# A change to a kernel

A Trainium2 kernel in Tile for eight cores. Each change is traced through the code before it is run; then its result is given, and at the end why.

## The inputs

From the reference program:

~~~python
D_MODEL = 1024
BATCH = 1
SEQ = 512
DEPTH = 2
HEAD_DIM = 64
SB_HEADS = 8
SB_WIDTH = SB_HEADS * HEAD_DIM
CONV_CH = 512
CONV_WIDTH = 3
ATT_HEADS = 16
KV_HEADS = 4
GQA_REP = ATT_HEADS // KV_HEADS
ATT_WIDTH = ATT_HEADS * HEAD_DIM
KV_WIDTH = KV_HEADS * HEAD_DIM
IDX_HEADS = 8
IDX_DIM = 64
TOPK_MAX = 256
REL_BUCKETS = 32
REL_MAX_DIST = 128
FFN_HIDDEN = ((-(-8 * D_MODEL // 3) + 255) // 256) * 256
QBLOCK = 128
EPS = 1e-6
N_EVEN = (DEPTH + 1) // 2
N_ODD = DEPTH // 2
EVEN_IN = 3 * SB_WIDTH + 3 * CONV_CH
ODD_IN = ATT_WIDTH + 2 * KV_WIDTH + IDX_HEADS * IDX_DIM + IDX_DIM + IDX_HEADS
kernel_name = "hybrid_stickbreak_shortconv_dsa_block"
_drawn_inputs = setup_float32
def setup_float32(seed: int = 0) -> dict:
    key = jax.random.key(0)
    ks = jax.random.split(key, 14)
    f32 = jnp.float32
    nrm = lambda k, shape, fan_in: jax.random.normal(k, shape, f32) * fan_in ** -0.5
    return {
        'x': jax.random.normal(ks[0], (BATCH, SEQ, D_MODEL), f32),
        'norm_mix': 1.0 + 0.01 * jax.random.normal(ks[1], (DEPTH, D_MODEL), f32),
        'norm_ffn': 1.0 + 0.01 * jax.random.normal(ks[2], (DEPTH, D_MODEL), f32),
        'ev_w_in': nrm(ks[3], (N_EVEN, D_MODEL, EVEN_IN), D_MODEL),
        'ev_conv_w': nrm(ks[4], (N_EVEN, CONV_WIDTH, CONV_CH), CONV_WIDTH),
        'ev_w_out': nrm(ks[5], (N_EVEN, SB_WIDTH + CONV_CH, D_MODEL), SB_WIDTH + CONV_CH),
        'od_w_in': nrm(ks[6], (N_ODD, D_MODEL, ODD_IN), D_MODEL),
        'od_q_gain': 1.0 + 0.01 * jax.random.normal(ks[7], (N_ODD, HEAD_DIM), f32),
        'od_k_gain': 1.0 + 0.01 * jax.random.normal(ks[8], (N_ODD, HEAD_DIM), f32),
        'od_w_out': nrm(ks[9], (N_ODD, ATT_WIDTH, D_MODEL), ATT_WIDTH),
        'rel_bias': 0.5 * jax.random.normal(ks[10], (REL_BUCKETS, ATT_HEADS), f32),
        'ffn_w_gate': nrm(ks[11], (DEPTH, D_MODEL, FFN_HIDDEN), D_MODEL),
        'ffn_w_up': nrm(ks[12], (DEPTH, D_MODEL, FFN_HIDDEN), D_MODEL),
        'ffn_w_down': nrm(ks[13], (DEPTH, FFN_HIDDEN, D_MODEL), FFN_HIDDEN),
    }
def setup_float32(seed=0):
    import zlib
    import numpy as np
    out = dict(_drawn_inputs(seed))
    spreads = {}
    factors = {'norm_mix': 3.191,
     'norm_ffn': 12.887,
     'od_q_gain': 48.44,
     'od_k_gain': 54.881,
     'rel_bias': 8.0}
    for name, (base, spread) in spreads.items():
        noise = np.random.default_rng([zlib.crc32(name.encode()), seed]).standard_normal(out[name].shape)
        drawn = base * np.exp(spread * noise) if base else spread * noise
        out[name] = __import__('jax').numpy.asarray(drawn.astype(out[name].dtype))
    for name, factor in factors.items():
        out[name] = (out[name] * factor).astype(out[name].dtype)
    return out
def setup_inputs():
    return {k: jnp.asarray(v).astype(jnp.bfloat16) for k, v in setup_float32(0).items()}
~~~

## The kernel

This version passes the check below. Parts that the changes do not touch are left out, as marked.

~~~python
import math
import numpy as np
import ml_dtypes
from contextlib import ExitStack
import concourse.bass as bass
from concourse import mybir
AF = mybir.ActivationFunctionType
ALU = mybir.AluOpType
AX = mybir.AxisListType
BF = mybir.dt.bfloat16
F16 = mybir.dt.float16
F32 = mybir.dt.float32
G = [list(range(8))]
CORE = ("core_a", "core_b", "hbm")
NEG = -1.0e30
EPS = 1e-6
ROUNDS = 7
HEADS = [(gp * 8 + r, gp * 8 + 4 + r) for gp in range(2) for r in range(4)]
LNEXP = "natural_log_exp_and_others"
def input_shard_spec():
    return {
        "ev_conv_w": (None, None, CORE),
        "ffn_w_gate": (None, None, CORE),
        "ffn_w_up": (None, None, CORE),
        "ffn_w_down": (None, CORE, None),
    }
def _bucket_of(dist):
    d = np.maximum(dist, 1).astype(np.float32)
    large = 16 + (np.log(d / np.float32(16)) / np.float32(math.log(8.0)) * np.float32(16)).astype(np.int32)
    large = np.minimum(large, 31)
    return np.where(dist < 16, dist, large)
def _consts():
    i = np.arange(128)
    same = (i[:, None] % 64) == (i[None, :] % 64)
# ... lines 35 to 52 left out
    same = ((i[:, None] % 64) == (i[None, :] % 64)).astype(float)
# ... lines 54 to 64 left out
def kernel(tc, ins, outs):
# ... lines 66 to 77 left out
    with es:
        W = es.enter_context(tc.sbuf_pool(name="w", bufs=1))
        A = es.enter_context(tc.sbuf_pool(name="a", bufs=1))
        P = es.enter_context(tc.psum_pool(name="p", bufs=1))
        D = es.enter_context(tc.tile_pool(name="d", bufs=1, space=bass.MemoryType.DRAM))
        pid = nc.sync.partition_id()
        def ps(tag, shape=None, dt=F32):
            return P.tile(shape or [128, 512], dt, name="ps_" + tag, tag=tag)
        def sb(name, shape, dt=BF, tag=None):
            return A.tile(shape, dt, name=name, tag=tag or name)
        def fit(name, tag, cap, shape, dt=BF):
            t = A.tile([128, cap], dt, name=name, tag=tag)
            n = math.prod(shape[1:])
            ap = t[0:shape[0], 0:n]
            if len(shape) == 3:
                ap = ap.rearrange("p (a b) -> p a b", a=shape[1])
            elif len(shape) == 4:
                ap = ap.rearrange("p (a b c) -> p a b c", a=shape[1], b=shape[2])
            return ap
        pin = tc.keep_in_program_order
        def pin_pool():
            sends = [i for i in nc.cur_bb.bb.instructions if "RemoteDMA" in type(i).__name__]
            if len(sends) > 1:
                tc.add_manual_dep(sends[-1], sends[-2].name,
                                  mybir.DependencyInfo(mybir.DependencyClass.NoSync, mybir.DependencyReason.DATA), reason="send order")
        def coll(o, i, **kw):
            with tc.collective(replica_groups=G, shared_outs=[o], sems=1) as cc:
                inc = cc.remote_dma_broadcast_einops(o, i, remote_sem=cc.sems[0], **kw)
                cc.wait_inc(cc.sems[0], inc, acquire=[o])
        tc.keep_in_program_order(nc.scalar.preload_act_table_set(LNEXP))
        xn = [fit(f"xn{i}", f"og{i}", 1024, [128, 1024]) for i in range(4)]
        ident_t = W.tile([128, 128], BF, name="ident")
        nc.gpsimd.dma_start(out=ident_t[:], in_=ident_d[:, :])
        ident = ident_t[:]
        gsrc = W.tile([32, 128], BF, name="gsrc")
        nc.scalar.dma_start(out=gsrc[0:16, :], in_=ins["norm_mix"].rearrange("l (k p) -> (l k) p", p=128))
        nc.scalar.dma_start(out=gsrc[16:32, :], in_=ins["norm_ffn"].rearrange("l (k p) -> (l k) p", p=128))
        for t in range(4):
            nc.sync.dma_start(out=xn[t][:], in_=x[0, t * 128:(t + 1) * 128, :])
        w0 = W.tile([128, 4096], BF, name="w0", tag="bias")[:, 0:3072].rearrange("p (k s c) -> p k s c", k=8, s=6)
        win = ins["ev_w_in"]
        for slot, sec in ((0, 0), (1, 3), (2, 1), (3, 4), (4, 2), (5, 5)):
            nc.sync.dma_start(
                out=w0[:, :, slot, :],
                in_=win[0, :, bass.ds(pid * 64 + sec * 512, 64)].rearrange("(k p) c -> p k c", p=128))
        C = W.tile([128, 2304], BF, name="C")
        nc.sync.dma_start(out=C[:, 0:384], in_=cst_d[:, 0:384])
        tri, m8, cmask, ones, block, anti, pairT, same, pairn = (C[:, 128 * k:128 * (k + 1)] for k in range(9))
        carry = C[:, 2176:2304]
        sel = C[:, 1152:2176].rearrange("p (h c m) -> p h c m", h=2, c=4)
        cw = W.tile([128, 3], BF, name="cw")
        xo = A.tile([128, 1024], BF, name="xo", tag="qs")[0:64]
        for c in range(4):
            nc.sync.dma_start(out=xo[16 * c:16 * c + 16, :], in_=x[0, bass.ds(pid * 16 + 128 * c, 16), :])
        nc.sync.dma_start(out=C[:, 384:1152], in_=cst_d[:, 384:1152])
        wo0 = W.tile([128, 8, 1024], BF, name="wo0", tag="wo")
        for hf in range(2):
            for q4 in range(4):
                nc.sync.dma_start(out=wo0[hf * 64:(hf + 1) * 64, 2 * q4:2 * q4 + 2, :],
                                  in_=ins["ev_w_out"][0, hf * 512 + q4 * 128:hf * 512 + (q4 + 1) * 128, :].rearrange("(c p) n -> p c n", p=64))
        wg = W.tile([128, 8, 384], BF, name="wg")
        wu = W.tile([128, 8, 384], BF, name="wu")
        wd = W.tile([128, 3, 1024], BF, name="wd")
# ... lines 141 to 143 left out
        def load_up(l, ks=range(4)):
            for k in ks:
                for t_, nm in ((wg, "ffn_w_gate"), (wu, "ffn_w_up")):
                    nc.sync.dma_start(out=t_[:, 2 * k:2 * k + 2, 0:352], in_=ins[nm][l, k * 256:(k + 1) * 256, :].rearrange("(k p) c -> p k c", p=128))
        def load_down(l):
            for k in range(2):
                nc.sync.dma_start(out=wd[:, k, :], in_=ins["ffn_w_down"][l, k * 128:(k + 1) * 128, :])
            nc.sync.dma_start(out=wd[0:96, 2, :], in_=ins["ffn_w_down"][l, 256:352, :])
        cm = W.tile([64, 512], BF, name="cm")
        for c in range(4):
            nc.sync.dma_start(out=cm[16 * c:16 * c + 16, :], in_=causal_d[bass.ds(pid * 16 + 128 * c, 16), :])
        load_up(0, (0, 1))
        cstf = W.tile([128, 258 + 3 * ROUNDS], F32, name="cstf")
        qkg = W.tile([128, 2], BF, name="qkg")
        rb = W.tile([32, 16], BF, name="rb")
        oh = W.tile([32, 512], BF, name="oh")
# ... lines 160 to 166 left out
        w1 = W.tile([128, 8, 2120], BF, name="w1")
        wid = W.tile([128, 8, 2, 64], BF, name="wid")
        gate_d = D.tile([8, 64], BF, name="gate_d")
        def after(n, ap, keep=lambda i: i):
            g = keep(nc.sync.dma_start(out=gate_d[n:n + 1, 0:ap.shape[1]], in_=ap))
            return tc.issue_after(g.ins)
        epsb = W.tile([128, 1], F32, name="epsb")
        nc.vector.memset(epsb[:], EPS)
        warm = W.tile([128, 512], BF, name="warm")
        nc.vector.memset(warm[:], 0.0)
        def warmup(n, lhsT=None, rhs=None, tag="t1"):
            pw_ = ps(tag)
            for _ in range(n):
                nc.tensor.matmul(pw_[:] if lhsT is None else pw_[0:lhsT.shape[1], :], lhsT if lhsT is not None else warm[:, 0:128], rhs if rhs is not None else warm[:], start=True, stop=True)
        mm = lambda *a, **k: pin(nc.tensor.matmul(*a, **k))
        act = lambda *a, **k: pin(nc.scalar.activation(*a, **k))
        dve = nc.vector
        ss = A.tile([128, 4], F32, name="ss")
        lnv = A.tile([128, 4], F32, name="lnv")
        rs = A.tile([128, 4], F32, name="rs")
        ptb = [[ps("z%d" % (2 * h + k), [128, 4, 256], BF) for k in range(2)] for h in range(2)]
        xTh = [A.tile([128, 8, 256], BF, name=f"xT{h}", tag=("xT", "xTb")[h]) for h in range(2)]
        pw0 = ps("t1")
        def square(t, eng):
            junk = sb("junk%d" % (t % 2), [128, 1024], BF, tag=("hl", "hr")[t % 2])
            if eng == 0:
                act(junk[:], xn[t][:], AF.Square, accum_out=ss[:, t:t + 1])
            else:
                pin(dve.scalar_tensor_tensor(out=junk[:], in0=xn[t][:], scalar=1.0, in1=xn[t][:],
                                             op0=ALU.mult, op1=ALU.mult, accum_out=ss[:, t:t + 1]))
        def fill0(n):
            for _ in range(n):
                mm(pw0[:], warm[:, 0:128], warm[:], start=True, stop=True)
        def turn_x(t):
            h, o = divmod(t, 2)
            for kt in range(8):
                pin(nc.tensor.transpose(ptb[h][kt // 4][:, kt % 4, o * 128:(o + 1) * 128], xn[t][:, kt * 128:(kt + 1) * 128], ident))
        def copy_x(h, kt, eng):
            src, g = ptb[h][kt // 4][:, kt % 4, :], gT[:, kt:kt + 1]
            if eng == 0:
                act(xTh[h][:, kt, :], src, AF.Copy, scale=g)
            else:
                pin(dve.tensor_scalar_mul(xTh[h][:, kt, :], src, g))
        fill0(6)
# ... lines 211 to 213 left out
        gT = W.tile([128, 32], F32, name="gT")
# ... lines 215 to 217 left out
        rhi = A.tile([128, 4], BF, name="rhi")
        rlo = A.tile([128, 4], BF, name="rlo")
        R = sb("R", [128, 512], F32, tag="x1")
        half = lambda h: slice(256 * h, 256 * h + 256)
        def row_scale(h):
            c_ = slice(2 * h, 2 * h + 2)
            act(lnv[:, c_], ss[:, c_], AF.Ln, bias=epsb[:], scale=1.0 / 1024)
            act(rs[:, c_], lnv[:, c_], AF.Exp, scale=-0.5)
        def split_scale(h):
            c_ = slice(2 * h, 2 * h + 2)
            pin(dve.tensor_copy(rhi[:, c_], rs[:, c_]))
            pin(dve.tensor_tensor(out=rlo[:, c_], in0=rs[:, c_], in1=rhi[:, c_], op=ALU.subtract))
        def spread_scale(h):
            pR = ps("z0", [128, 256])
            for t in range(2):
                for k, r_ in enumerate((rhi, rlo)):
                    mm(pR[:, t * 128:(t + 1) * 128], r_[:, 2 * h + t:2 * h + t + 1].to_broadcast([128, 128]), ident, start=k == 0, stop=k == 1)
            return pR
        kts = (4, 5, 6, 7, 0, 1, 2, 3)
        def proj(pp, slots, h, part=slice(0, 8)):
            for kt in kts[part]:
                mm(pp, w0[:, kt, slots, :], xTh[h][:, kt, :], start=kt == kts[0], stop=kt == kts[-1])
# ... lines 240 to 242 left out
        for kt in range(8):
            copy_x(0, kt, 0 if kt < 4 else 1)
        row_scale(0)
        square(2, 0)
# ... lines 247 to 253 left out
        pA0 = ps("b0", [128, 256])
        proj(pA0[:], slice(0, 2), 0)
        pR = spread_scale(0)
        square(3, 0)
        row_scale(1)
        act(R[:, half(0)], pR[:], AF.Copy)
        pA1 = ps("z3", [128, 256])
        proj(pA1[:], slice(0, 2), 1, slice(0, 4))
        pB0 = ps("b1", [128, 256])
        proj(pB0[:], slice(2, 4), 0)
        proj(pA1[:], slice(0, 2), 1, slice(4, 8))
        AT = A.tile([128, 512], BF, name="AT")
        BT = A.tile([128, 512], BF, name="BT")
        CV = A.tile([128, 512], BF, name="CV", tag="catR")
        gg = A.tile([128, 512], BF, name="gg")
        yy = fit("yy", "fsum0", 512, [128, 512], F32)
        cwf = A.tile([128, 3], F32, name="cwf")
        h_ = slice(64, 128)
        def scaled(dst, src, h):
            pin(dve.tensor_tensor(out=dst[:, half(h)], in0=src[:], in1=R[:, half(h)], op=ALU.mult))
        def gate(h):
            pin(dve.tensor_tensor(out=gg[h_, half(h)], in0=BT[h_, half(h)], in1=CV[h_, half(h)], op=ALU.mult))
        def conv0(h):
            if h:
                act(yy[h_, half(h)], gg[h_, half(h)], AF.Copy, scale=cwf[h_, 2:3])
            else:
                pin(dve.tensor_scalar_mul(yy[h_, half(h)], gg[h_, half(h)], cwf[h_, 2:3]))
        def conv(h, eng):
            a, b = 256 * h, 256 * h + 256
            for k in (1, 2):
                a_ = max(a, k)
                pin(dve.scalar_tensor_tensor(out=yy[h_, a_:b], in0=gg[h_, a_ - k:b - k], scalar=cwf[h_, 2 - k:3 - k], in1=yy[h_, a_:b], op0=ALU.mult, op1=ALU.add))
            pin(eng.tensor_tensor(out=cat4[h_, 2 * h:2 * h + 2], in0=own(AT[h_])[:, 2 * h:2 * h + 2], in1=own(yy[h_])[:, 2 * h:2 * h + 2], op=ALU.mult))
        cat = A.tile([128, 512], BF, name="cat")
        own = lambda ap: ap.rearrange("p (c s f) -> p c s f", c=4, s=8)
        cat4 = cat[:].rearrange("p (s c f) -> p c s f", s=8, c=4)
        split_scale(1)
# ... lines 291 to 293 left out
        pB1 = ps("z2", [128, 256])
        proj(pB1[:], slice(2, 4), 1)
        pC0 = ps("t0", [128, 256])
        proj(pC0[:], slice(4, 6), 0, slice(0, 4))
        act(R[:, half(1)], pR[:], AF.Copy)
        pin(nc.scalar.preload_act_table(AF.Softplus))
# ... lines 300 to 314 left out
        pin(dve.tensor_tensor(out=later[1][:], in0=spt[2][:, 128:256], in1=spt[3][:], op=ALU.add))
        pin(dve.tensor_tensor(out=later[0][:, 0:128], in0=spt[1][:, 128:256], in1=spt[2][:, 0:128], op=ALU.add))
        pin(dve.tensor_tensor(out=later[0][:, 128:256], in0=spt[1][:, 256:384], in1=later[1][:], op=ALU.add))
        proj(pC0[:], slice(4, 6), 0, slice(4, 8))
        scaled(CV, pC0, 0)
        gate(0)
        conv0(0)
        pC1 = ps("b1", [128, 256])
        proj(pC1[:], slice(4, 6), 1)
        scaled(CV, pC1, 1)
        gate(1)
        wts = {}
        for b in (3, 2, 1, 0):
            if b == 0:
# ... lines 329 to 331 left out
                vS0 = A.tile([128, 4, 64], BF, name="vS0")
# ... lines 333 to 354 left out
        xoT = A.tile([128, 8, 64], BF, name="xoT")
        pin(dve.tensor_copy(xoT[:], pxo[:]))
        ebf = W.tile([16, 1024], BF, name="ebf")
# ... lines 358 to 360 left out
        ed = D.tile([16, 1024], BF, name="ed")
# ... lines 362 to 364 left out
        catR = A.tile([128, 8, 64], BF, name="catR")
        coll(catR[:], cat[:].rearrange("p (s f) -> p s f", s=8), rearrange="R p S f -> S p R f")
        warmup(1, lhsT=cat[:, 0:128], tag="z1")
        def count(rows):
            return len(range(64)[rows])
        class Norm:
            def __init__(self, gcol, name):
                self.gcol, self.name = gcol, name
                self.pn = ps("t1", [128, 64])
                self.xg = sb("xg", [128, 8, 64], F32)
                self.sq = sb("sq", [128, 8, 64], BF)
            def feed(self, xt, kts=(0, 8), rows=slice(0, 64), mm=True, gain=True):
                (a, b) = kts
                pin(nc.scalar.activation(self.sq[:, a:b, rows], xt[:, a:b, rows], AF.Square))
                if mm:
                    self.sums(kts, rows)
                if gain:
                    self.gain(xt, kts, rows)
            def gain(self, xt, kts=(0, 8), rows=slice(0, 64), eng=None, to=None):
                (a, b) = kts
                pin((eng or nc.vector).tensor_tensor(out=(self.xg if to is None else to)[:, a:b, rows], in0=xt[:, a:b, rows],
                                            in1=gT[:, self.gcol + a:self.gcol + b].unsqueeze(2).to_broadcast([128, b - a, rows.stop - rows.start]), op=ALU.mult))
            def sums(self, kts, rows):
                for kt in range(*kts):
                    self.last = nc.tensor.matmul(self.pn[:, rows], ones, self.sq[:, kt, rows], start=kt == 0, stop=kt == 7, skip_group_check=True)
                    pin(self.last)
            def rstd(self, parts=(slice(0, 64),), k=0):
                if k == 0:
                    self.l = sb("nl", [128, 64], F32)
                    self.r = sb("nr", [128, 64], F32)
                rows = parts[k]
                nc.scalar.activation(self.l[:, rows], self.pn[:, rows], AF.Ln, bias=epsb[:], scale=1.0 / 1024)
                return nc.scalar.activation(self.r[:, rows], self.l[:, rows], AF.Exp, scale=-0.5)
            def apply(self, h, kts=(0, 8), rows=slice(0, 64)):
                (a, b) = kts
                return nc.vector.tensor_tensor(out=h, in0=self.xg[:, a:b, rows],
                                        in1=self.r[:, rows].unsqueeze(1).to_broadcast([128, b - a, count(rows)]), op=ALU.mult)
        def out_proj(w_, a_, tags, xres, xout, gcol, name, parts, RC, l):
            spans = ((0, 4), (4, 7), (7, 8))
            def stages(hs, send, spread_r):
                nm = Norm(gcol, name)
                first = [i for i, r in enumerate(RC) if parts[0].start <= r.start < parts[0].stop]
                def project(k, j):
                    a, b = spans[j]
                    po = ps(tags[k][j], [128, b - a, 32])
                    for ct in range(a, b):
                        for c in range(8):
                            pin(nc.tensor.matmul(po[:, ct - a, :], w_()[:, c, ct * 128:(ct + 1) * 128], a_(k, c), start=c == 0, stop=c == 7))
                    return po
                def residual(k, j, po):
                    a, b = spans[j]
                    pin(nc.vector.tensor_tensor(out=xout[:, a:b, parts[k]], in0=po[:], in1=xres[:, a:b, parts[k]], op=ALU.add))
                    nm.feed(xout, kts=spans[j], rows=parts[k], gain=False, mm=False)
                def raw(a, b):
                    pin(nc.vector.tensor_tensor(out=hs[0][:, a:b, :], in0=xout[:, a:b, RC[0]],
                                                in1=gT[:, gcol + a:gcol + b].unsqueeze(2).to_broadcast([128, b - a, count(RC[0])]), op=ALU.mult))
                for j in range(3):
                    residual(0, j, project(0, j))
                    if j != 1:
                        raw(*((0, 4), (), (4, 8))[j])
                        send(0, j // 2)
                for i in first[1:]:
                    nm.gain(xout, rows=RC[i])
                po = project(1, 0)
                nm.sums((0, 8), parts[0])
                pin(nm.rstd(parts, 0))
                residual(1, 0, po)
                for i in first[1:]:
                    pin(nm.apply(hs[i][:], rows=RC[i]))
                    send(i)
                spread_r(nm.r[:, RC[0]])
                if l == 0:
                    with after(6, hs[1][0:1, 0, 0:12]):
                        load_down(0)
                for j in (1, 2):
                    residual(1, j, project(1, j))
                def late():
                    nm.sums((0, 8), parts[1])
                    nm.gain(xout, rows=parts[1])
                    pin(nm.rstd(parts, 1))
                    pin(nc.scalar.preload_act_table(AF.Silu))
                    for i in range(len(RC)):
                        if i not in first:
                            pin(nm.apply(hs[i][:], rows=RC[i]))
                            send(i)
                    if l == 0:
                        with after(1, hs[-1][0:1, 0, 0:12]):
                            nc.sync.dma_start(out=cstf[:], in_=cstf_d[:, :])
                            for k in range(4):
                                nc.sync.dma_start(out=w1[:, 2 * k:2 * k + 2, 1536:2120], in_=w1v[:, 2 * k:2 * k + 2, 1536:2120])
                            nc.sync.dma_start(out=ed[:], in_=ebf[:])
                return late
            return stages
        x1 = A.tile([128, 8, 64], F32, name="x1")
        def ffn(RC, l, stages, more, back, steps, sems, outs_):
            NR = len(RC)
            hs = [fit(f"hs{l}_{i}", f"hs{i}", 160, [128, 8, count(rows)]) for i, rows in enumerate(RC)]
            halls = [fit(f"hall{l}_{i}", f"hall{i}", 1280, [128, 8, 8 * count(rows)] if i else [128, 2, 8, 4 * count(rows)]) for i, rows in enumerate(RC)]
            n0 = count(RC[0])
            rall = A.tile([128, 8, n0], F32, name=f"rall{l}")
            with tc.collective(replica_groups=G, shared_outs=[t[:] for t in halls] + outs_ + [rall[:]], sems=NR + sems + 2) as cc:
                def spread_r(r):
                    inc = cc.remote_dma_broadcast_einops(rall[:], r, remote_sem=cc.sems[NR + sems], repeat="R p f -> S p R f")
                    pin_pool()
                    cc.wait_inc(cc.sems[NR + sems], inc, acquire=[rall[:]])
                def send(i, k=None):
                    to, src = (halls[i], hs[i]) if i else (halls[0][:, k], hs[0][:, 4 * k:4 * k + 4, :])
                    sem = cc.sems[NR + sems + 1 if k else i]
                    inc = cc.remote_dma_broadcast_einops(to, src.rearrange("p k f -> p (k f)"), remote_sem=sem, repeat="R p f -> S p R f")
                    pin_pool()
                    cc.wait_inc(sem, inc, acquire=[to])
                late = stages(hs, send, spread_r)
                hds = {}
                def front(i):
                    n = count(RC[i])
                    pg = ps(("b0", "z0")[i % 2], [128, 3, 8 * n])
                    pu = ps(("b1", "z1")[i % 2], [128, 3, 8 * n])
                    for m in range(3):
                        for pp, w_ in ((pg, wg), (pu, wu)):
                            for kt in range(8):
                                pin(nc.tensor.matmul(pp[:, m, :], w_[:, kt, m * 128:(m + 1) * 128], halls[i][:, :, kt * n:(kt + 1) * n] if i else halls[0][:, kt // 4, :, kt % 4 * n:(kt % 4 + 1) * n], start=kt == 0, stop=kt == 7))
                        if i == 0 and m == 0:
                            late()
                            more(cc, halls)
                    sg = fit(f"sgl{l}_{i}", f"sg{i % 2}", 480, [128, 3, 8 * n], F32)
                    if i == 0:
                        scale = rall[:].rearrange("p r f -> p (r f)").unsqueeze(1).to_broadcast([128, 3, 8 * n])
                        pin(nc.vector.tensor_tensor(out=sg[:], in0=pg[:], in1=scale, op=ALU.mult))
                        pin(nc.scalar.activation(sg[:], sg[:], AF.Silu))
                        pin(nc.gpsimd.tensor_tensor(out=sg[:], in0=sg[:], in1=scale, op=ALU.mult))
                    else:
                        pin(nc.scalar.activation(sg[:], pg[:], AF.Silu))
                    hd = fit(f"hid{l}_{i}", f"hid{i % 2}", 480, [128, 3, 8 * n])
                    pin(nc.vector.tensor_tensor(out=hd[:], in0=pu[:], in1=sg[:], op=ALU.mult))
                    hds[i] = hd
                for step, i in steps:
                    if step == "front":
                        front(i)
                    elif step == "back":
                        back(cc, i, hds[i])
                    else:
                        step(cc, i)
        def down(part, hd, n, tags, act_only=False):
            per = 1024 // (8 * n) // 2
            per = min(per, 8 // len(tags)) if len(tags) > 2 else per
            ct = k = 0
            while ct < 8:
                c1 = min(ct + per, 8)
                pd = ps(tags[k % len(tags)], [128, c1 - ct, 8 * n])
                for c in range(ct, c1):
                    for m in range(3):
                        pin(nc.tensor.matmul(pd[:, c - ct, :], wd[:, m, c * 128:(c + 1) * 128], hd[:, m, :], start=m == 0, stop=m == 2))
                dst, src = part(ct, c1, pd)
                if k % 2 == 0 or act_only:
                    cp = nc.scalar.activation(dst, src, AF.Copy)
                else:
                    cp = nc.vector.tensor_copy(dst, src)
                pin(cp)
                ct, k = c1, k + 1
        x2 = A.tile([128, 8, 64], F32, name="x2")
        RC0 = (slice(0, 12), slice(12, 32), slice(32, 52), slice(52, 64))
        NR = len(RC0)
        xb = A.tile([128, 8, 64], BF, name="xb", tag="x3b")
        recs = [fit(f"rec0_{i}", f"rec{i}", 1280, [128, 8, 8 * count(r)]) for i, r in enumerate(RC0)]
        nm1 = []
        def more0(cc, halls):
            pass
        bias = W.tile([128, 4096], BF, name="bias", tag="bias")[:].rearrange("p (k c) -> p k c", k=8)
        def back0(cc, i, hd):
            n = count(RC0[i])
            part = fit(f"part0_{i}", f"part{i}", 1280, [128, 8, 8, n])
            down(lambda c, d, pd: (part[:, :, c:d, :], pd[:].rearrange("p c (s f) -> p s c f", s=8)), hd, n,
                 ("b0", "b1", "z0", "z3") if i == NR - 1 else ("z2", "z3"))
            if i != 2:
                with after((2, 4, 0, 5)[i], part[0:1, 0, 7 if i else 0, 0:12]):
                    if i == 0:
                        for k in range(4):
                            nc.sync.dma_start(out=w1[:, 2 * k:2 * k + 2, 1024:1536], in_=w1v[:, 2 * k:2 * k + 2, 1024:1536])
                    for k in ((0, 1), (2, 3, 4, 5), (), (6, 7))[i]:
                        nc.sync.dma_start(out=w1[:, k, 0:1024], in_=w1v[:, k, 0:1024])
            inc = cc.remote_dma_broadcast_einops(recs[i][:], part[:].rearrange("p s c f -> p s (c f)"), remote_sem=cc.sems[NR + i], rearrange="R p S f -> S p R f")
            cc.wait_inc(cc.sems[NR + i], inc, acquire=[recs[i][:]])
# ... lines 547 to 552 left out
        def total0(cc, i):
# ... lines 554 to 557 left out
            if i < 1:
                psum = fit(f"fsum{i}", f"fsum{i}", 512, [128, 8, n], F32)
                pin(nc.vector.tensor_reduce(out=psum[:].rearrange("p c f -> p (c f)"), in_=recs[i][:].rearrange("p s f -> p f s"), op=ALU.add, axis=AX.X))
            else:
                psum = ps(("z2", "t0", "z1")[i - 1], [128, 8, n])
                for s in range(8):
# ... lines 564 to 566 left out
            if i != 2:
                rows = slice(RC0[2].start, 64) if i == 3 else rows
                nm1[0].gain(x2, rows=rows, to=xb)
                nm1[0].gain(x2, rows=rows, eng=nc.gpsimd)
        def sums0(cc, i):
            nm1[0].sums((0, 8), slice(RC0[1].start, 64) if i else RC0[0])
        def fill(n):
            def f(cc, tag):
                wps = ps(tag)
                for _ in range(n):
                    pin(nc.tensor.matmul(wps[:], warm[:, 0:128], warm[:], start=True, stop=True))
            return f
        halves = (slice(0, 32), slice(32, 64))
        ffn(RC0, 0, out_proj(lambda: wo0, lambda k, c: catR[:, c, halves[k]], (("b0", "b1", "z0"), ("z1", "z2", "z3")), xoT, x1, 16, "h0", halves, RC0, 0),
            more0, back0,
            [("front", 0), ("front", 1), ("back", 0), ("front", 2), ("back", 1), (total0, 0), ("front", 3), (sums0, 0), ("back", 2), ("back", 3),
# ... lines 583 to 586 left out
        h1 = A.tile([128, 8, 64], BF, name="h1")
        qi = A.tile([128, 4, 128], BF, name="qi")
        qb = A.tile([128, 8, 128], BF, name="qb")
        nc.gpsimd.memset(qi[:], 0.0)
        nc.gpsimd.memset(qb[:], 0.0)
        gq = W.tile([128, 2], F32, name="gq")
        kiT = A.tile([128, 64], BF, name="kiT")
        kiA = A.tile([128, 8, 64], BF, name="kiA")
        kA = fit("kA", "xT", 4096, [128, 8, 128])
        vD = D.tile([8, 64, 256], BF, name="vD")
        vS = A.tile([128, 4, 256], BF, name="vS")
        kn = A.tile([128, 128], BF, name="kn")
        kc = A.tile([128, 128], F32, name="kc")
        vO = A.tile([64, 256], BF, name="vO")
        wsel = A.tile([128, 4], F32, name="wsel")
        dwt = A.tile([128, 4, 128], BF, name="dwt")
        dwn = A.tile([128, 4, 128], BF, name="dwn")
# ... lines 604 to 607 left out
        rmx = A.tile([128, 2], F32, name="rmx")
        thr = A.tile([128, ROUNDS, 2], F32, name="thr")
        rg = A.tile([128, 1], F32, name="rg")
        offs = A.tile([128, ROUNDS * 3], F32, name="offs")
        base = A.tile([128, 2], F32, name="base")
        klim = A.tile([128, 2], F32, name="klim")
        nc.gpsimd.memset(klim[:, 0:1], 384.0)
        nc.gpsimd.memset(klim[:, 1:2], 256.0)
        pre = A.tile([128, ROUNDS, 2], F32, name="pre")
        cnt = A.tile([128, ROUNDS, 2], F32, name="cnt")
        cnd = A.tile([128, ROUNDS, 2], BF, name="cnd")
        at = A.tile([128, 2, 8, 32], BF, name="at")
        nmx = A.tile([128, 8], F32, name="nmx")
        mm = lambda *a, **k: pin(nc.tensor.matmul(*a, **k))
        act = lambda *a, **k: pin(nc.scalar.activation(*a, **k))
        dve = nc.vector
        def dummies(n, tag):
            pw_ = ps(tag) if isinstance(tag, str) else tag
            for _ in range(n):
                mm(pw_[:], warm[:, 0:128], warm[:], start=True, stop=True)
        with tc.collective(replica_groups=G, shared_outs=[kiA[:], kA[:], vD[:]], sems=3) as cc:
# ... lines 629 to 636 left out
            r2 = A.tile([128, 2], F32, name="r2")
# ... lines 638 to 642 left out
            with after(3, kiA[0:1, 0, 0:16]):
                nc.sync.dma_start(out=C[:, 1152:2304], in_=cst_d[:, 1152:2304])
                wo1 = W.tile([128, 8, 1024], BF, name="wo1", tag="wo")
                for h2 in range(2):
                    if h2:
                        for gp in range(2):
                            for h in range(8):
                                ew = bass.AP(ed[:].tensor, (gp * 8 + h) * 1024, [[1, 16], [128, 4], [1, 624]])
                                nc.sync.dma_start(out=bias[16 * h:16 * h + 16, 4 * gp:4 * gp + 4, :], in_=ew[:, :, bass.ds(112 - pid * 16, 512)])
                    for q4 in range(2):
                        r0 = HEADS[4 * q4][h2] * 64
                        for q2 in range(2):
                            nc.sync.dma_start(out=wo1[h2 * 64:(h2 + 1) * 64, 4 * q4 + 2 * q2:4 * q4 + 2 * q2 + 2, :],
                                              in_=ins["od_w_out"][0, r0 + q2 * 128:r0 + (q2 + 1) * 128, :].rearrange("(c p) n -> p c n", p=64))
            for h2 in range(2):
# ... lines 658 to 665 left out
            for h2 in range(2):
                s = slice(64 * h2, 64 * h2 + 64)
                pin(dve.tensor_scalar(out=wsel[s, :], in0=pwv[s, :, h2], scalar1=r2[s, 1:2], scalar2=sc_, op0=ALU.mult, op1=ALU.mult))
            for k in range(2):
                for s in (slice(0, 64), slice(64, 128)):
                    act(qi[s, 2 * k:2 * k + 2, s], pqi[k][s], AF.Copy)
            for hp in range(4):
# ... lines 673 to 680 left out
            def q_proj(n):
                for _ in range(min(n, len(groups))):
                    j, h2 = groups.pop(0)
                    c0 = HEADS[j][h2] * 64
                    for kt in range(8):
                        mm(pq[h2 * 64:h2 * 64 + 64, j * 64:(j + 1) * 64], w1[:, kt, c0:c0 + 64], h1[:, kt, :], start=kt == 0, stop=kt == 7)
            rls = []
            for hp in range(4):
# ... lines 689 to 691 left out
                if hp % 2 == 0:
                    act(rl[:], pdt[:], AF.Relu)
                else:
                    pin(dve.tensor_scalar_max(rl[:], pdt[:], 0.0))
                rls.append(rl)
            def score(p_, w_, hp, first=False):
                return mm(p_[:], w_[:, hp, :], rls[hp][:], start=first, stop=hp == 3, skip_group_check=True)
# ... lines 699 to 719 left out
            def bias_mm(c, gps_, tag):
                w = 128 * (c + 1)
                pl = lgp[c] = ps(tag, [128, len(gps_), w])
                flat = pl[:].rearrange("p a b -> p (a b)")
                if len(gps_) > 1:
                    mm(flat, warm[:, 0:128], warm[:, 0:2 * w], start=True, stop=False, skip_group_check=True)
                for k, gp in enumerate(gps_):
                    lg[c, gp] = pl[:, k, :]
                    mm(lg[c, gp], anti, bias[:, 4 * gp + 3 - c, 0:w], start=len(gps_) == 1, stop=False, skip_group_check=True)
            def qk_mm(c, gps_):
                for gp in gps_:
                    mm(lg[c, gp], qb[:, 4 * gp + c, :], kA[:, :, gp * 64:(gp + 1) * 64].rearrange("p r (c f) -> p c r f", c=4)[:, 0:c + 1],
                       start=False, stop=c == 0, skip_group_check=True)
            def mask_mm(c, gps_, m, last):
                w = 128 * (c + 1)
                for gp in gps_:
                    mm(lg[c, gp][:, 0:min(w, 256)], sel[:, 1, c, :], m[:, 0:min(w, 256)], start=False, stop=last, skip_group_check=True)
                    if w > 256:
                        mm(lg[c, gp][:, 256:w], sel[:, 0, c, :], m[:, 0:w - 256], start=False, stop=last, skip_group_check=True)
            psk = []
            def cut_scores(h):
                if h == 0:
                    psk.append(ps("t0", [128, 256]))
                s, c_ = slice(64 * h, 64 * h + 64), slice(256 - 256 * h, 512 - 256 * h)
                mm(psk[0][s, :], pairT[0:64, s], cm[:, c_], start=True, stop=False, skip_group_check=True)
                for hp in range(4):
                    mm(psk[0][s, :], dwt[:, hp, s], rls[hp][:, c_], start=False, stop=hp == 3, skip_group_check=True)
            jd = sb("jd", [128, 512], BF, tag="AT")
            ja = sb("ja", [128, 512], BF, tag="BT")
            stp = lambda r: offs[:, 2 * ROUNDS + r:1 + 2 * ROUNDS + r]
            pnn = ps("t1", [128, ROUNDS])
            for r in range(ROUNDS):
                act(ja[:], psc[:], AF.Sign, scale=-1.0, bias=thr[:, r, 1:2], accum_out=cnt[:, r, 1:2])
                pin(dve.tensor_scalar(out=jd[:], in0=sca, scalar1=thr[:, r, 0:1], scalar2=None, op0=ALU.is_lt, op1=ALU.add, accum_out=cnt[:, r, 0:1]))
                pin(dve.tensor_tensor(out=cnd[:, r, :], in0=cnt[:, r, :], in1=klim[:], op=ALU.is_le))
                mm(pnn[:, r:r + 1], same, cnd[:, r, 0:1], start=True, stop=False, skip_group_check=True)
                mm(pnn[:, r:r + 1], same, cnd[:, r, 1:2], start=False, stop=True, skip_group_check=True)
                pin(dve.tensor_scalar_add(pre[:, r, :], offs[:, 2 * r:2 + 2 * r], thr[:, r, 0:1]))
                if r + 1 < ROUNDS:
                    pin(dve.scalar_tensor_tensor(out=thr[:, r + 1, :], in0=pnn[:, r:r + 1].to_broadcast([128, 2]), scalar=stp(r), in1=pre[:, r, :], op0=ALU.mult, op1=ALU.add))
                if r == 0:
                    act(hsq[:, 0:128], pkk[:], AF.Square)
                    act(kc[:], pkk[:], AF.Copy, scale=gq[:, 1:2])
                    q_proj(3)
                    psk_ = ps("z2", [128, 128])
                    mm(psk_[:], block, hsq[:, 0:128], start=True, stop=True)
                    q_proj(4)
                elif r == 1:
                    q_proj(4)
                    act(hl[:, 0:128], psk_[:], AF.Ln, bias=epsb[:], scale=1.0 / 64)
                    act(hr[:, 0:128], hl[:, 0:128], AF.Exp, scale=-0.5)
                    pin(nc.gpsimd.tensor_tensor(out=kn[:], in0=kc[:], in1=hr[:, 0:128], op=ALU.mult))
                    inc = cc.remote_dma_broadcast_einops(kA, kn[:], remote_sem=cc.sems[1], repeat="R p f -> S p R f")
                    pin_pool()
                    cc.wait_inc(cc.sems[1], inc, acquire=[kA])
                elif r == 2:
                    act(hsq[:], pq[:], AF.Square)
                    act(qs[:, 0:256], pq[:, 0:256], AF.Copy)
                    pss = ps("z2", [128, 512])
                    mm(pss[:], block, hsq[:], start=True, stop=True)
                    pv = ps("z1", [64, 256])
                    for kt in range(6):
                        mm(pv[:], h1[:, kt, :], w1[:, kt, 1280:1536], start=kt == 0, stop=False)
                elif r == 3:
                    act(hl[:], pss[:], AF.Ln, bias=epsb[:], scale=1.0 / 64)
                    for kt in range(6, 8):
                        mm(pv[:], h1[:, kt, :], w1[:, kt, 1280:1536], start=False, stop=kt == 7)
                    cut_scores(0)
                    dummies(1, "z0")
                elif r == 4:
                    act(hr[:], hl[:], AF.Exp, scale=-0.5)
                    act(qs[:, 256:512], pq[:, 256:512], AF.Copy)
                    for gp in range(2):
                        for h2 in range(2):
                            s = slice(h2 * 64, h2 * 64 + 64)
                            v4 = lambda ap: ap[s, gp * 256:(gp + 1) * 256].rearrange("p (r c f) -> p c r f", r=4, c=4)
                            pin(nc.gpsimd.tensor_tensor(out=qb[s, gp * 4:gp * 4 + 4, s].rearrange("p c (r f) -> p c r f", r=4), in0=v4(qs), in1=v4(hr), op=ALU.mult))
                    cut_scores(1)
                    dummies(1, "z0")
                elif r == 5:
                    act(vO[:], pv[:], AF.Copy)
                    inc = cc.remote_dma_broadcast_einops(vD[:], vO[:], remote_sem=cc.sems[2], repeat="R p f -> S R p f")
                    pin_pool()
                    cc.wait_inc(cc.sems[2], inc, acquire=[vD[:]])
                    for q in range(8):
                        vload = nc.sync.dma_start(out=vS[16 * q:16 * q + 16, :, :], in_=vD[q].rearrange("(c f) n -> f c n", c=4))
                    bias_mm(3, (0,), "z0")
                    bias_mm(2, (0,), "z2")
                    bias_mm(3, (1,), "z1")
                    bias_mm(2, (1,), "b0")
            pin(dve.scalar_tensor_tensor(out=base[:], in0=pnn[:, ROUNDS - 1:ROUNDS].to_broadcast([128, 2]), scalar=stp(ROUNDS - 1), in1=pre[:, ROUNDS - 1, :], op0=ALU.mult, op1=ALU.add))
        with tc.issue_after(vload.ins):
            load_up(1)
            load_down(1)
        qk_mm(3, (0,))
        qk_mm(2, (0,))
        qk_mm(3, (1,))
        qk_mm(2, (1,))
        lo_, hi_ = base[:, 0:1], base[:, 1:2]
        psk = psk[0]
        ul = sb("ul", [128, 256], BF)
        ee = sb("ee", [128, 256], BF)
        cu = sb("cu", [128, 256], F16)
        vv = sb("vv", [128, 256], BF)
        cts = A.tile([128, 2], F32, name="cts")
        ctb = A.tile([128, 2], BF, name="ctb")
        room = A.tile([128, 1], F32, name="room")
        prm = ps("t1", [128, 1])
        pin(dve.tensor_scalar(out=ul[:], in0=psk[:], scalar1=lo_, scalar2=None, op0=ALU.is_lt, op1=ALU.add, accum_out=cts[:, 0:1]))
        pin(dve.scalar_tensor_tensor(out=ee[:], in0=psk[:], scalar=hi_, in1=ul[:], op0=ALU.is_lt, op1=ALU.subtract, accum_out=cts[:, 1:2]))
        act(ctb[:], cts[:], AF.Copy)
        mask_mm(3, (0, 1), ul, False)
        mask_mm(2, (0,), ul, False)
        mm(prm[:], same, ctb[:, 0:1], start=True, stop=False, skip_group_check=True)
        mm(prm[:], carry, ctb[:, 1:2], start=False, stop=True, skip_group_check=True)
        mask_mm(2, (1,), ul, False)
        pin(dve.tensor_tensor_scan(out=cu[:, ::-1], data0=ee[:, ::-1], data1=warm[:, 0:256], initial=0.0, op0=ALU.add, op1=ALU.add))
        pin(dve.tensor_scalar(out=room[:], in0=prm[:], scalar1=-1.0, scalar2=384.0, op0=ALU.mult, op1=ALU.add))
        pin(dve.scalar_tensor_tensor(out=vv[:], in0=cu[:], scalar=room[:], in1=ee[:], op0=ALU.is_le, op1=ALU.mult))
        bias_mm(1, (0, 1), "z3")
        mask_mm(3, (0, 1), vv, True)
        mask_mm(2, (0, 1), vv, True)
        qk_mm(1, (0, 1))
        prs, pts, pat = {}, {}, [ps("b1", [128, 2, 4, 32]), None]
        def r_max(c):
            if c < 2:
                pair = lgp[c][:]
                pin(dve.tensor_reduce(out=nmx[:, 2 * c:2 * c + 2], in_=pair, op=ALU.max, axis=AX.X, negate=True))
            else:
                for gp in range(2):
                    q = 2 * c + gp
                    pin(dve.reduce_max(out=nmx[:, q:q + 1], in_=lg[c, gp], axis=AX.X, negate=True))
        def expo(c, gp):
            q, w = 2 * c + gp, 128 * (c + 1)
            prs[q] = fit(f"pr{q}", ("part", "rec")[gp] + str(c), 1280, [128, w])
            act(prs[q], lg[c, gp], AF.Exp, bias=nmx[:, q:q + 1])
        units = [[(3, 0)], [(3, 1)], [(2, 0)], [(2, 1)], [(1, 0), (1, 1)], [(0, 0), (0, 1)]]
        def turn(u, tag):
            n = units[u][0][0] + 1
            pts[u] = ps(tag, [128, len(units[u]) * n, 128], BF)
            for j, (c, gp) in enumerate(units[u]):
                for kt in range(n):
                    pin(nc.tensor.transpose(pts[u][:, j * n + kt, :], prs[2 * c + gp][:, kt * 128:(kt + 1) * 128], ident))
        def spread(u):
            n = len(units[u]) * (units[u][0][0] + 1)
            prT[u] = A.tile([128, n, 128], BF, name=f"prT{u}", tag="prT%d" % (u % 4))
            pin(dve.tensor_copy(prT[u][:], pts[u][:]))
        def apply_v(u):
            for j, (c, gp) in enumerate(units[u]):
                n = c + 1
                for h2 in range(2):
                    s = slice(h2 * 64, h2 * 64 + 64)
                    g = 2 * gp + h2
                    for d in range(2):
                        dst = (low[:, d] if c < 2 else pat[d])[s, gp, :, 16 * (c % 2):16 * (c % 2) + 16]
                        for kt in range(n):
                            mm(dst, ones[:, 0:64] if d else vS[:, kt, g * 64:(g + 1) * 64], prT[u][:, j * n + kt, s],
                               start=kt == 0, stop=kt == n - 1, skip_group_check=True)
        lden = fit("lden", "hl", 512, [128, 2, 8, 32], F32)
        rden = fit("rden", "hr", 512, [128, 2, 8, 32], F32)
        def inverse(k, sums):
            act(lden[:, k], sums.rearrange("p a b c -> p (a b) c"), AF.Ln)
            act(rden[:, k], lden[:, k], AF.Exp, scale=-1.0)
        def settle(k, vals):
            pin(dve.tensor_tensor(out=at[:, k], in0=vals.rearrange("p a b c -> p (a b) c"), in1=rden[:, k], op=ALU.mult))
        prT = {}
        r_max(3)
        expo(3, 0)
        expo(3, 1)
        mask_mm(1, (0, 1), ul, False)
        mask_mm(1, (0, 1), vv, True)
        bias_mm(0, (0, 1), "t0")
        qk_mm(0, (0, 1))
        r_max(2)
        expo(2, 0)
        expo(2, 1)
        turn(0, "t1")
        spread(0)
        pat[1] = ps("z0", [128, 2, 4, 32])
        turn(1, "z1")
        r_max(1)
        expo(1, 0)
        expo(1, 1)
        spread(1)
        turn(2, "z2")
        apply_v(0)
        spread(2)
        turn(3, "t1")
        r_max(0)
        expo(0, 0)
        expo(0, 1)
        spread(3)
        apply_v(1)
        apply_v(2)
        turn(4, "z1")
        spread(4)
        apply_v(3)
        inverse(0, pat[1][:])
        turn(5, "z2")
        spread(5)
        low = ps("b0", [128, 2, 2, 4, 32])
        apply_v(4)
        settle(0, pat[0][:])
        apply_v(5)
        inverse(1, low[:, 1])
        settle(1, low[:, 0])
        x3b = A.tile([128, 8, 64], BF, name="x3b", tag="x3b")
        x3r = A.tile([128, 8, 64], BF, name="x3r")
        RC1 = (slice(48, 64), slice(32, 48), slice(16, 32), slice(0, 16, 2), slice(1, 16, 2))
        NR1 = len(RC1)
        recf = [fit(f"recf{i}", f"rec{i}", 1280, [128, 8, 8 * count(r)]) for i, r in enumerate(RC1)]
        outg = [fit(f"outg{i}", f"og{i}", 1024, [8 * count(r), 8, 128]) for i, r in enumerate(RC1)]
        lastp, outd = [], {}
        x3 = A.tile([128, 8, 64], F32, name="x3", tag="x1")
        def more1(cc, halls):
            pin(nc.vector.tensor_copy(x3b[:], x3[:]))
            inc = cc.remote_dma_broadcast_einops(x3r[:], x3b[:], remote_sem=cc.sems[3 * NR1], rearrange="R p S f -> S p R f")
            pin_pool()
            cc.wait_inc(cc.sems[3 * NR1], inc, acquire=[x3r[:]])
        def back1(cc, i, hd):
            n = count(RC1[i])
            part = fit(f"part1_{i}", f"part{i}", 1280, [128, 8, 8 * n])
            lastp[:] = [part]
            if i in (1, 2):
                for q in ((2,), (3, 4))[i - 1]:
                    x3c[q] = A.tile([128, 8 * count(RC1[q])], BF, name=f"x3c{q}")
                    pin(nc.vector.tensor_copy(x3c[q][:].rearrange("p (r f) -> p r f", r=8), x3r[:, :, RC1[q]]))
            down(lambda c, d, pd: (part[:, c:d, :], pd[:]), hd, n,
                 ("z2", "z0", "z1", "b0") if i == NR1 - 1 else ("z3", "z2"), act_only=i in (1, 2, 3))
            inc = cc.remote_dma_broadcast_einops(recf[i][:], part[:], remote_sem=cc.sems[NR1 + i], rearrange="R p S f -> S p R f")
            cc.wait_inc(cc.sems[NR1 + i], inc, acquire=[recf[i][:]])
            pin_pool()
        tots, x3c = {}, {}
        def total1(cc, i):
            n = count(RC1[i])
            fs = A.tile([128, 8 * n], F32, name=f"fsm{i}")
            tots[i] = A.tile([128, 8 * n], BF, name=f"tot{i}")
            pin(nc.vector.tensor_reduce(out=fs[:], in_=recf[i][:].rearrange("p s f -> p f s"), op=ALU.add, axis=AX.X))
            pin(nc.vector.tensor_tensor(out=tots[i][:].rearrange("p (r f) -> p r f", r=8), in0=fs[:].rearrange("p (r f) -> p r f", r=8), in1=x3r[:, :, RC1[i]], op=ALU.add))
        def fin1(cc, i):
            n = count(RC1[i])
            pf = ps(("t0", "t1")[i % 2], [8 * n, 128])
            if i in tots:
                pin(nc.tensor.matmul(pf[:], tots[i][:], ident, start=True, stop=True))
            else:
                pin(nc.tensor.matmul(pf[:], x3c[i][:], ident, start=True, stop=False))
                for s in range(8):
                    pin(nc.tensor.matmul(pf[:], recf[i][:, s, :], ident, start=False, stop=s == 7))
            fo = A.tile([8 * n, 128], BF, name=f"fo{i}")
            if i == 1:
                pin(nc.scalar.activation(fo[:], pf[:], AF.Copy))
            else:
                pin(nc.vector.tensor_copy(fo[:], pf[:]))
            inc = cc.remote_dma_broadcast_einops(outg[i][:], fo[:], remote_sem=cc.sems[2 * NR1 + i], repeat="R p f -> S p R f")
            cc.wait_inc(cc.sems[2 * NR1 + i], inc, acquire=[outg[i][:]])
            pin_pool()
            c, step = RC1[i].start // 16, RC1[i].step or 1
            dst = out[0, 128 * c:128 * c + 128, :].rearrange("(p g) n -> g p n", g=step)[RC1[i].start % 16]
            outd[i] = lambda r: pin(nc.sync.dma_start(out=dst[r], in_=outg[i][r].rearrange("p s c -> p (s c)")))
            outd[i](slice(0, 48) if i == 1 else slice(0, 8 * n))
        def store1(cc, i):
            with after(7, lastp[0][0:1, 4, 0:16], pin):
                outd[i](slice(48, 128))
        ffn(RC1, 1, out_proj(lambda: wo1, lambda k, c: at[:, k, c, :], (("z1", "z3", "t0"), ("z2", "b1", "z0")), x2, x3, 24, "h2", halves[::-1], RC1, 1),
            more1, back1,
            [("front", 0), ("front", 1), ("back", 0), (total1, 0), ("front", 2), ("back", 1), (fin1, 0), ("front", 3), ("back", 2), (total1, 1), ("back", 3), (fin1, 1), ("front", 4),
             (fin1, 2), ("back", 4), (store1, 1), (fin1, 3), (fill(3), "z3"), (fin1, 4)],
            2 * NR1 + 1, [t[:] for t in recf] + [t[:] for t in outg] + [x3r[:]])
~~~

## The check

Each version is built for the chip and then run in the instruction-level simulator with its race detector on. The run must end, and the outputs must be finite and agree with the reference within bounds. A version can fail by a data race, a semaphore race, a deadlock, NaN or inf, wrong values, a read of memory that it has not written, or a refusal by the build. The simulator fills memory that was never written with NaN and refuses most reads of bytes that still belong to an earlier tile. Tile gives a tile its slot at its first write; tiles of one tag take their slots in the order in which the code first writes them, while other ready work may be reordered; a deadlock over slots is found when the kernel is built.

## Change 1, to the kernel above

~~~diff
--- before.py
+++ after.py
@@ -975,7 +975,7 @@
             pin_pool()
             c, step = RC1[i].start // 16, RC1[i].step or 1
             dst = out[0, 128 * c:128 * c + 128, :].rearrange("(p g) n -> g p n", g=step)[RC1[i].start % 16]
-            outd[i] = lambda r: pin(nc.sync.dma_start(out=dst[r], in_=outg[i][r].rearrange("p s c -> p (s c)")))
+            outd[i] = lambda r: pin((nc.scalar if i == NR1 - 1 else nc.sync).dma_start(out=dst[r], in_=outg[i][r].rearrange("p s c -> p (s c)")))
             outd[i](slice(0, 48) if i == 1 else slice(0, 8 * n))
         def store1(cc, i):
             with after(7, lastp[0][0:1, 4, 0:16], pin):
~~~

### Trace

1. The diff has one hunk, in `fin1`. The lambda stored in `outd[i]` picks its DMA issuer: `nc.scalar` when `i == NR1 - 1`, otherwise `nc.sync`. It touches the final stores from `outg[i]` (tags `og0` to `og4`) into `out`. No shape, PSUM bank, pool tag or semaphore index is edited.

2. Which stores move? `RC1` has five entries, so `NR1` is 5 and only `i == 4` changes. Could the lambda see a later `i`? It closes over the parameter of its own `fin1` call, as it does over `dst`. `store1(cc, 1)` calls `outd[1]` after `fin1(2)`, but that closure still holds 1 and still selects `nc.sync`. `NR1 = len(RC1)` is bound before `ffn` runs. The names resolve.

3. Does the delayed store keep its ordering? `with after(7, lastp[0][0:1, 4, 0:16], pin)` issues the gate on `nc.sync` and attaches edges to instructions traced on that engine. `outd[1](slice(48, 128))` remains on that engine. The moved store is not inside any `after` block, so no gate on the Sync queue was meant to hold it. This closes.

4. Operands by hand. First trip, `i = 0`: slice(48, 64), n = 16, `c = 3`, step 1, `dst` is rows 384 to 511, 128 partitions, on Sync. Middle, `i = 3`: slice(0, 16, 2), n = 8, `c = 0`, g = 2, index 0, even rows of 0 to 127, 64 partitions, on Sync. Last, `i = 4`: slice(1, 16, 2), n = 8, `1 // 16 = 0`, g = 2, index 1, odd rows, 64 partitions, on Scalar. The source is `outg[4]`, [64, 8, 128] bf16 flattened to [64, 1024]; the destination is [64, 1024]. Both are in range and the sizes match.

5. Is the operation legal on the Scalar queue? The Trainium skill's DMA page states that plain DMAs issued from ACT are hardware-generated, like those from SP. This one has no transpose, cast or accumulation: `fo`, `outg` and the source are BF, and the destination keeps the expression that Sync used. It moves 64 contiguous rows of 2048 bytes, far below 65,535 descriptors per engine. The existing `gsrc` loads also issue from `nc.scalar`.

6. Who writes `outg[4]` before the read? `remote_dma_broadcast_einops(outg[i][:], fo[:], remote_sem=cc.sems[2 * NR1 + i], ...)` uses semaphore 14 for `i = 4`. Then `cc.wait_inc(cc.sems[2 * NR1 + i], inc, acquire=[outg[i][:]])` makes the tile acquired, and the store is traced after it. Is the acquire tied to Sync only? The same helper gates tensor reads of `halls`, vector reads of `recf` and Sync reads of `outg`, so it acts through the tile's access history rather than one engine. A Scalar reader gets its dependency from that history. Closed by the `acquire` argument.

7. Could semaphore 14 gain a second waiter or incrementer? The allocation is `NR + sems + 2` = 5 + 11 + 2 = 18. `x3r` uses 15, `rall` uses 16, and the second piece of `halls[0]` uses 17. Index 14 belongs only to `outg[4]`. The DMA's local completion semaphore is assigned by the framework. No shared count is introduced by the code.

8. Can Scalar now block something needed by that arrival? The last steps are `(fin1, 3), (fill(3), "z3"), (fin1, 4)`. For `i = 4`, `pf` goes through Tensor and `fo` through `nc.vector.tensor_copy`, since only `i == 1` uses `nc.scalar.activation`. The matmuls need `recf[4]`, whose `down` copies on Scalar and Vector are issued in `back(4)`, earlier than the store. The send follows and the store comes last. No printed Scalar instruction comes after the store, on this core or in a peer's send path. The pinned Scalar DMA therefore holds up nothing that it waits for, and no cycle forms.

9. Do two queues now write `out` unordered? Stores 3 and 4 cover even and odd rows of 0 to 127. Their address spans interleave but the bytes are disjoint: rows of 1024 bf16, each written once. The skill says even one queue does not order writes, so the Sync placement was not what kept them apart. Stores 0, 1 and 2 cover rows 384 to 511, 256 to 383 and 128 to 255. No overlap.

10. Could `outg[4]` or its source slot be reused early? Tag `og4` has no earlier holder, as `xn` uses only `og0` to `og3`, and nothing printed takes it later. Its release depends on every accessor, the Scalar DMA included. The kernel tail drains the outstanding DMAs. Space is unchanged.

11. The change moves one plain store to another legal hardware queue. The riskiest access is the Scalar-queue read of `outg[4]` after remote writes, closed by `acquire=[outg[i][:]]` on semaphore 14. Data and destinations are unchanged and no later Scalar work depends on it. The forecast is a pass.

Verdict before the run: it passes the check (chance of passing: 95 in 100).

### Result

The version passed the check.

## Why change 1 passed

A near version read memory that it had not written, or went out of bounds:

~~~text
concourse.bass_interp.WorkerFailure: Worker process crashed during simulation: 1 (exit code 1), 2 (exit code 1), 4 (exit code 1), 5 (exit code 1), 6 (exit code 1), 7 (exit code 1), 8 (exit code 1)
Worker 1 raised ValueError: outg3_1788: access pattern [[12288, 8], [1, 12288]] at element offset 0, with 2-byte elements, spans bytes [0, 24576) of each partition, counted from the tensor's first byte there, but the tensor's bytes there are [0, 2048). On trn2 a run past the end does not wrap into the next partition: it lands on whatever is allocated after the tensor in the same one. Keep the access inside the tensor, or allocate one tensor that covers the whole range
[cut]
~~~

From that version to this one:

~~~diff
--- before.py
+++ after.py
@@ -926,5 +926,5 @@
         x3b = A.tile([128, 8, 64], BF, name="x3b", tag="x3b")
         x3r = A.tile([128, 8, 64], BF, name="x3r")
-        RC1 = (slice(48, 64), slice(32, 48), slice(16, 32), slice(0, 12), slice(12, 16))
+        RC1 = (slice(48, 64), slice(32, 48), slice(16, 32), slice(0, 16, 2), slice(1, 16, 2))
         NR1 = len(RC1)
         recf = [fit(f"recf{i}", f"rec{i}", 1280, [128, 8, 8 * count(r)]) for i, r in enumerate(RC1)]
@@ -974,15 +974,11 @@
             cc.wait_inc(cc.sems[2 * NR1 + i], inc, acquire=[outg[i][:]])
             pin_pool()
-            c, f0 = RC1[i].start // 16, RC1[i].start % 16
-            dst = out[0, 128 * c:128 * c + 128, :].rearrange("(r f) n -> r f n", f=16)[:, f0:f0 + n]
-            def store(a, b):
-                o, g = dst[a:b], outg[i][a * n:b * n].rearrange("p s c -> p (s c)")
-                pin(nc.sync.dma_start(out=o.rearrange("r f n -> (r f) n") if n == 16 else o,
-                                      in_=g if n == 16 else g.rearrange("(r f) n -> r f n", f=n)))
-            outd[i] = store
-            store(0, 3 if i == 1 else 8)
+            c, step = RC1[i].start // 16, RC1[i].step or 1
+            dst = out[0, 128 * c:128 * c + 128, :].rearrange("(p g) n -> g p n", g=step)[RC1[i].start % 16]
+            outd[i] = lambda r: pin((nc.scalar if i == NR1 - 1 else nc.sync).dma_start(out=dst[r], in_=outg[i][r].rearrange("p s c -> p (s c)")))
+            outd[i](slice(0, 48) if i == 1 else slice(0, 8 * n))
         def store1(cc, i):
             with after(7, lastp[0][0:1, 4, 0:16], pin):
-                outd[i](3, 8)
+                outd[i](slice(48, 128))
         ffn(RC1, 1, out_proj(lambda: wo1, lambda k, c: at[:, k, c, :], (("z1", "z3", "t0"), ("z2", "b1", "z0")), x2, x3, 24, "h2", halves[::-1], RC1, 1),
             more1, back1,
~~~

The place most open to breaking is the on-chip operand of the final store. Here `outg[i][r].rearrange("p s c -> p (s c)")` merges only free dimensions: each partition supplies one 1024-element row, 2048 bytes. The even/odd split moves into the DRAM side, `rearrange("(p g) n -> g p n", g=step)`, so partition 8r+f maps to output row 16r+2f for `i = 3`, and to 16r+2f+1 for `i = 4`.

The near version had `slice(0, 12)`, so n = 12, and took `g.rearrange("(r f) n -> r f n", f=n)` on the source. Twelve partitions of 1024 elements fold into a later dimension of 12288. The message shows exactly that, `[[12288, 8], [1, 12288]]` on outg3, 24576 bytes against 2048. The deciding rule is in the message and in the Trainium skill's SBUF and DMA pages: partitions come from dim 0 alone, and a run past the row stays in the same partition.

Moving the last store to `nc.scalar` changes no operand. `cc.wait_inc` itself holds no engine; it is this core's read of `outg[4]`, named in `acquire=`, that waits, on Scalar too. No printed Scalar instruction follows it.

The trace in hindsight. The forecast was right. Step 6 decided the read after the remote writes, and step 8 the queue: Scalar may stall on the arrival, but `("back", 4)` with its Scalar copies precedes the store, and `fo` for `i = 4` is a Vector copy. Recounted: 5 + 11 + 2 = 18 semaphores, with 14, 15, 16 and 17 separate; 64 rows of 2048 bytes. Step 4 matched shapes and partition counts but did not ask whether a partition step sat outside dim 0, the near version's fault; its [64, 1024] source does satisfy that. Step 10's claim about `og4` rests on the printed lines, some being left out. The pass settles the doubt about acquire on a Scalar reader for the simulator; a chip was not run.

To carry over. When a final store is regrouped or moved to another DMA queue, check that the SBUF side steps partitions in dim 0 only, that the acquired buffer is the one read, and that nothing the arrival needs is queued behind the store.
